# A change to a kernel

A Trainium2 kernel in raw Bass. Each change is traced through the code before it is run; then its result is given, and at the end why.

## The inputs

From the reference program:

~~~python
D_MODEL = 1024
BATCH = 1
SEQ = 512
DEPTH = 1
GRID_W = 64
F32 = jnp.float32
EPS = 1e-6
HY_WIDTH = D_MODEL // 4
NA_HEAD_DIM = 64
NA_WIDTH = D_MODEL // 2
NA_HEADS = NA_WIDTH // NA_HEAD_DIM
POOL_WIDTH = D_MODEL // 4
POOL_WINDOWS = (2, 4, 8, 16)
POOL_GROUPS = len(POOL_WINDOWS)
POOL_GROUP_DIM = POOL_WIDTH // POOL_GROUPS
IN_WIDTH = 3 * HY_WIDTH + 3 * NA_WIDTH + POOL_WIDTH
SHORT_CONV = 3
FILTER_EMB = 33
FILTER_BANDS = (FILTER_EMB - 1) // 2
FILTER_HIDDEN = 64
DECAY_FAST = 0.3
DECAY_SLOW = 1.5
DECAY_TARGET = 1e-2
NA_KH_MAX = 8
NA_KW = 16
N_EXPERTS = 16
EC_CAPACITY = 2
EXPERT_FF = 2 * D_MODEL
PLE_DIM = 256
GDN_HEADS = 4
GDN_DK = 128
GDN_DV = 128
CONV_WIDTH = 4
MLSTM_HEADS = 4
MLSTM_DQK = 64
MLSTM_DV = 128
CHUNK = 64
D_FF = -(-(8 * D_MODEL) // (3 * 256)) * 256
GDN_QK = GDN_HEADS * GDN_DK
GDN_V = GDN_HEADS * GDN_DV
ML_QK = MLSTM_HEADS * MLSTM_DQK
ML_V = MLSTM_HEADS * MLSTM_DV
CONV_CH = 2 * GDN_QK + GDN_V
NORM_EPS = 1e-6
def setup_inputs(seed=0):
    out = dict(first_inputs(seed))
    for name, value in second_inputs(seed + 1).items():
        if name != "x":
            out[name + "_2"] = value
    return out
def setup_inputs(seed=0):
    import zlib
    import numpy as np
    out = dict(_drawn_inputs(seed))
    spreads = {}
    factors = {'hy_short_b': 2.855,
     'hy_f_b1': 2.999,
     'hy_f_b2': 3.029,
     'hy_f_freq': 4.141,
     'na_rpb': 3.772,
     'mix_norm_g': 2.669,
     'norm2_g': 4.101,
     'gdn_norm_2': 4.219,
     'ml_i_bias_2': 200.0,
     'ml_norm_2': 3.859,
     'g_ple_2': 136.068,
     'g_ffn_2': 2.78}
    for name, (base, spread) in spreads.items():
        noise = np.random.default_rng([zlib.crc32(name.encode()), seed]).standard_normal(out[name].shape)
        drawn = base * np.exp(spread * noise) if base else spread * noise
        out[name] = __import__('jax').numpy.asarray(drawn.astype(out[name].dtype))
    for name, factor in factors.items():
        out[name] = (out[name] * factor).astype(out[name].dtype)
    return out
~~~

## The kernel

This version passes the check below. Parts that the changes do not touch are left out, as marked.

~~~python
from contextlib import ExitStack
import numpy as np
import concourse.bass as bass
from concourse import mybir
F32 = mybir.dt.float32
F32R = mybir.dt.float32r
ACT = mybir.ActivationFunctionType
ALU = mybir.AluOpType
AX = mybir.AxisListType
P = 128
D = 1024
L = 512
NT = L // P
KD = D // P
EPS = 1e-6
HY, NAW, PW = D // 4, D // 2, D // 4
NH, HD = 8, 64
# ... lines 18 to 22 left out
NKEY = KC * ROWS
# ... lines 24 to 31 left out
GH, DK = 4, 128
# ... lines 33 to 40 left out
R = 4
WCH = 2048
MSLOT = 4096
N_IN1, N_OUT1 = 10, 4
N_QKV, N_ASIDE, N_SG, N_BR = 12, 12, 16, 4
U_GATES = 4
U_MV = N_QKV + 1
# ... lines 48 to 60 left out
C_PG = C_PLE + N_PLE
# ... lines 62 to 83 left out
N_ROW = 656
SHARED = {
# ... lines 86 to 94 stand in the diff
    "act_squares": (("xhi_made", 8), ("xsq_made", 4), ("psq_made", 2), ("nsq_made", 4), ("n2sq_made", 4), ("osq_made", 2), ("mixhi_made", 8)),
    "dve_squares": (("xlo_made", 8), ("hsq_made", 2), ("oTlo_made", 8), ("mixlo_made", 8)),
    "act_steps": (("decay_made", 4), ("fh_made", 2), ("va_copied", 7), ("z_copied", 4), ("pmix_copied", 2), ("rs_made", 8),
        ("ot_copied", 4), ("h2_first", 1), ("lg_exp", 1), ("h2_made", 3), ("gates_copied", 1), ("beta_made", 1), ("glog_made", 1), ("eg_made", 1),
# ... lines 99 to 113 left out
def program(nc, A, out):
    ctx = ExitStack()
    with ctx:
        arena_at = -(-nc.sbuf_base // 32) * 32
        arena = ctx.enter_context(nc.sbuf_tensor("arena", [P, 53200], F32))
        bank = [ctx.enter_context(nc.psum_tensor(f"bank{i}", [P, 512], F32)) for i in range(6)]
# ... lines 120 to 123 left out
        def S(name):
            sem = SHARED_AT[name][0] if name in SHARED_AT else name
            if sem not in named:
                named[sem] = ctx.enter_context(nc.semaphore(sem))
            return named[sem]
        def nth(name, n):
            return SHARED_AT[name][1] + n if name in SHARED_AT else n
# ... lines 131 to 138 left out
        def rounded(name, start, n):
            return nc.alloc_sbuf_tensor_at(name, [P, n], F32R, offset=arena_at + 4 * start)[:, :]
        x_res = view(0, NT, D)
        hT = view(4096, KD, L)
        ident = view(8192, P)
        ones = view(8320, P)
        utri = view(8448, P)
# ... lines 146 to 151 left out
        B = 11024 + WCH * R
# ... lines 153 to 202 left out
        bias = view(B + 27648, 3, NH * NKEY)
# ... lines 204 to 241 left out
        qkv = view(B + 4096, 12, L)
        gzT = view(B + 10240, 4, L)
        moT = view(B + 12288, 4, L)
# ... lines 245 to 247 left out
        GS = B + 19472
# ... lines 249 to 251 left out
        beta = view(GS + 256, NT, 4)
        gg = view(GS + 272, NT, 4)
        lf = view(GS + 288, NT, 4)
        ip = view(GS + 304, NT, 4)
        gc = view(GS + 320, NT, 4)
        eg = view(GS + 336, NT, 4)
        ebg = view(GS + 352, NT, 4)
# ... lines 259 to 263 left out
        T0 = B + 20480
        def tmp(i, n=1):
            return view(T0 + 512 * i, 512 * n)
# ... lines 267 to 273 left out
            def wait(self, n=None):
                self.eng.wait_ge(S(self.name), self.n if n is None else n)
# ... lines 276 to 296 left out
        blk = grow[:, 0:7 * P].rearrange("p (l c) -> p l c", c=P)
        maT = view(T0, 4, 512)
# ... lines 299 to 305 left out
        moff = [tmp(20), tmp(21)]
        xw = [tmp(22), tmp(23)]
        tin = view(0, 4, 512)
        tit = view(2048, 4, 512)
        wneg = view(B + 8192, 4, 512)
        vnew = [tmp(20), tmp(21)]
        state = tmp(22)
        egl = gsm[:, 0:16]
# ... lines 314 to 320 stand in the diff
        mvbank = [bank[5], bank[7], bank[0], bank[1]]
        l2bank = [bank[4], bank[6]]
        hhi = [rounded(f"input_rounded{k}", 4096 + 512 * k, L) for k in range(KD)]
        wlo = [rounded(f"weight_rest{i}", 11024 + WCH * i, WCH) for i in range(R)]
        def unit_chunk(j):
            return C_RING + (j - U_RING) // 2
        def unit_raw(j):
# ... lines 328 to 333 stand in the diff
        ahi = [rounded(f"hidden_rounded{k}", B + 512 * k if k < 8 else B + 13312 + 512 * k, L) for k in range(NFT)]
        fsilu = [view(B + 16384 + 512 * i, 512) for i in range(2)]
# ... lines 336 to 359 left out
        def norm_squares(act, norm, ready, step):
            for i in range(NT + 1):
# ... lines 362 to 367 left out
                if i:
                    act.wait_ge(S("norm_var"), NT * norm + i)
                    v = nstat[norm][:, i - 1:i]
                    act.activation(v, v, ACT.Sqrt).then_inc(S("norm_sd"), 1)
        def norm_var(dve, norm, i):
            dve.wait_ge(S("norm_sq"), NT * norm + i + 1)
            v = nstat[norm][:, i:i + 1]
            dve.tensor_scalar(v, v, 1.0 / D, EPS, ALU.mult, ALU.add).then_inc(S("norm_var"), 1)
# ... lines 376 to 391 left out
        def split_turn_act(act, norm, gain):
            for k in range(KD):
                act.wait_ge(S("norm_turned"), KD * (norm - N3) + k + 1)
                act.activation(hhi[k], bank[6 + k % 2][:, :], ACT.Copy, scale=col(gain, k)).then_inc(S("norm_ta"), 1)
        def split_turn_dve(dve, norm, gain):
            for k in range(KD):
                dve.wait_ge(S("norm_ta"), KD * (norm - N3) + k + 1)
                dve.scalar_tensor_tensor(out=hlo[k], in0=bank[6 + k % 2][:, :], scalar=col(gain, k),
                                         in1=hhi[k], op0=ALU.mult, op1=ALU.subtract).then_inc(S("norm_tv"), 1)
# ... lines 401 to 409 left out
        def second_pool(pool):
            pool.wait_ge(S("y_part"), NP * NFC)
            pool.memset(mv.rearrange("p i (h d) -> p (i h) d", d=129)[:, :, 128:129], 1.0).then_inc(S("mv_one"), 1)
# ... lines 413 to 433 stand in the diff
                    mm(b, wh[:, k, :], chlo[k], start=False, stop=False)
                    last = mm(b, wh[:, k, :], hhi[k], start=False, stop=k == KD - 1)
                if ks[-1] == KD - 1:
                    last.then_inc(S("unit_done"), 1)
# ... lines 438 to 450 stand in the diff
                for j in range(2):
                    pe.wait_ge(S("ulo_made"), j + 1)
                    wl = unit_lo(j).rearrange("p (k n) -> p k n", n=P)
                    for k in range(KD):
                        last = mm(bank[j][:, :], wl[:, k, :], hhi[k], start=False, stop=k == KD - 1)
                    last.then_inc(S("unit_done"), 1)
            def value_half(s, q):
# ... lines 458 to 464 stand in the diff
                    mm(b, chlo[k][:, t], wh, start=k == 0, stop=False)
                    mm(b, hhi[k][:, t], wl, start=False, stop=False)
                    last = mm(b, hhi[k][:, t], wh, start=False, stop=k == KD - 1)
                    if k == KD - 1 and i < NT - 1:
                        last.then_inc(S("mv_filled"), 1)
                if q == 1:
                    last.then_inc(S("unit_done"), 1)
            def aside(j):
                v, half = j // 2, j % 2
                if half == 0:
                    if v >= 2:
                        pe.wait_ge(S("aside_out"), v - 1)
                    elif v == 0:
                        pe.wait_ge(S("l2_sd"), 8)
# ... lines 479 to 484 stand in the diff
            for i in range(NT):
                last = mm(bank[7][:, P * i:P * i + P], r13[:, i:i + 1].to_broadcast([P, P]), ident, start=True, stop=True)
# ... lines 487 to 489 left out
            for u in range(4, N_QKV):
                pe.wait_ge(S("cv_done"), nth("cv_done", u - 3))
                unit_products(qkv_unit(u), bank[u % 4][:, :])
                if u == 4:
                    pe.wait_ge(S("gates_copied"), nth("gates_copied", 1))
# ... lines 495 to 521 stand in the diff
                    pe.wait_ge(S("mv_copied"), NT)
                for h in range(4):
                    mm(hv(bank[0], h), gg[:, n, h:h + 1].to_broadcast([P, P]), utri, start=True, stop=True)
# ... lines 525 to 527 left out
                for h in range(4):
                    mm(hv(bank[2], h), qkv[:, 4 + h, t], qkv[:, h, t], start=True, stop=True)
                for h in range(4):
                    last = mm(hv(bank[3], h), qkv[:, 4 + h, t], qkv[:, 4 + h, t], start=True, stop=True)
# ... lines 532 to 537 stand in the diff
                for j in range(3 if n < 3 else 1):
                    aside(2 + 3 * n + j)
            for n in range(4):
                pe.wait_ge(S("tt_made"), n + 1)
                if n == 0:
                    pe.wait_ge(S("prep_done"), nth("prep_done", 4))
                if n >= 2:
                    pe.wait_ge(S("t_made"), n - 1)
# ... lines 546 to 548 left out
            def x_of(u):
                n = u % 4
                pe.wait_ge(S("moff_made"), u + 1)
                pe.wait_ge(S("t_made"), u - 3)
# ... lines 553 to 556 left out
                last.then_inc(S("x_filled"), 1)
            x_of(4)
            for u in range(4, 28):
# ... lines 560 to 563 left out
                if u >= 6:
                    pe.wait_ge(S("tt_made"), u - 1)
# ... lines 566 to 570 left out
                if u < 24:
                    pe.wait_ge(S("tt_made"), u + 1)
                    pe.wait_ge(S("t_made"), u - 1)
# ... lines 574 to 581 left out
            for n in range(4):
                pe.wait_ge(S("tt_made"), 25 + n)
                if n == 0:
                    pe.wait_ge(S("aside_out"), N_ASIDE)
                if n:
                    pe.wait_ge(S("w_made"), nth("w_made", n))
# ... lines 588 to 590 left out
            pe.wait_ge(S("w_made"), nth("w_made", 4))
            pe.wait_ge(S("st_made"), 1)
            for n in range(4):
# ... lines 594 to 599 left out
                pe.wait_ge(S("vn_made"), nth("vn_made", n + 1))
                if n >= 2:
                    pe.wait_ge(S("oa_made"), nth("oa_made", n - 1))
# ... lines 603 to 611 left out
            pe.wait_ge(S("gg_made"), 4)
            pe.wait_ge(S("oa_made"), nth("oa_made", 4))
# ... lines 614 to 652 left out
            for br in range(2):
# ... lines 654 to 667 left out
                for f in range(8 * br, 8 * br + 8):
# ... lines 669 to 673 left out
                    wh = bhi[c % 2].rearrange("p (k n) -> p k n", n=512)
# ... lines 675 to 683 left out
            for j in range(4):
                n, kk = divmod(j, 2)
                pe.wait_ge(S("blo_made"), nth("blo_made", 4 + j + 1))
                wh = bhi[j % 2].rearrange("p (k n) -> p k n", n=512)
# ... lines 688 to 702 left out
            pe.wait_ge(S("out2_added"), nth("out2_added", 8))
            norm_turn_pe(pe, turn, N4)
            def up_tile(c, parts, f2, done):
                for which in range(2):
                    pe.wait_ge(S("wlo_made"), parts + which)
                    wh = whi[(c + which) % R].rearrange("p (k n) -> p k n", n=256)
# ... lines 709 to 725 left out
            for n in range(2):
                for d in range(6):
# ... lines 728 to 732 left out
                    wh = whi[c % R].rearrange("p (k n) -> p k n", n=512)
# ... lines 734 to 745 left out
            pe.wait_ge(S("down_added"), nth("down_added", 4))
            wait_chunk(pe, C_PLE)
            w = slot(C_PLE).rearrange("p (k n) -> p k n", n=1024)
            for u in range(8):
                i, n = u // 2, u % 2
                if u >= 4:
                    pe.wait_ge(S("pw_made"), nth("pw_made", u - 3))
# ... lines 753 to 756 left out
            pe.wait_ge(S("pw_made"), nth("pw_made", 8))
            norm_turn_pe(pe, turn, N5)
            pe.wait_ge(S("down_added"), nth("down_added", 8))
            for i in range(NT):
                t = slice(P * i, P * i + P)
                for n in range(2):
                    u = 2 * i + n
                    if u >= 4:
                        pe.wait_ge(S("pg_copied"), nth("pg_copied", u - 3))
                    for k in range(KD):
# ... lines 767 to 769 left out
                        wh = whi[(C_PG + j) % R].rearrange("p (k n) -> p k n", n=512)
# ... lines 771 to 776 left out
        def second_dve(dve, own):
            stt = dve.scalar_tensor_tensor
            tt = dve.tensor_tensor
            ts = dve.tensor_scalar
# ... lines 781 to 787 stand in the diff
                    .then_inc(S("norm_tv"), 1)
            rest_unit(0)
            rest_unit(1)
            dve.wait_ge(S("gfirst_in"), 16)
# ... lines 792 to 797 stand in the diff
            own(ts(veps, r1b, EPS, None, ALU.mult))
            own.wait()
            dve.wait_ge(S("norm_sq"), NT)
            stt(out=r13, in0=s3, scalar=1.0 / D, in1=veps, op0=ALU.mult, op1=ALU.add).then_inc(S("norm_var"), NT)
# ... lines 802 to 820 stand in the diff
                            op0=ALU.mult, op1=ALU.add))
# ... lines 822 to 829 stand in the diff
                    g3 = bank[6][:, 0:64].rearrange("p (i g) -> p i g", g=16)
                    own(tt(out=gate, in0=g3, in1=r13.unsqueeze(2).to_broadcast([P, NT, 16]), op=ALU.mult))
# ... lines 832 to 836 left out
                    stt(out=gl_, in0=gx, scalar=-1.0, in1=gx, op0=ALU.mult, op1=ALU.max).then_inc(S("gabs_made"), 1)
                if u == 6:
# ... lines 839 to 841 left out
                    stt(out=gg, in0=gg, scalar=-1.0, in1=ea.unsqueeze(1).to_broadcast([P, NT, 4]), op0=ALU.mult,
                        op1=ALU.mult).then_inc(S("gg_made"), 1)
                    stt(out=lf, in0=gx[:, :, 4:8], scalar=0.0, in1=gl_[:, :, 4:8], op0=ALU.min, op1=ALU.subtract)\
# ... lines 845 to 863 stand in the diff
                ps = bank[6 + v % 2][:, :]
                dve.wait_ge(S("unit_done"), U_ASIDE + v + 1)
                if v < 2:
                    last = stt(out=mq[:, v, :], in0=ps, scalar=MQ ** -0.5, in1=rrow, op0=ALU.mult, op1=ALU.mult)
                elif v < 4:
                    last = tt(out=mk[:, v - 2, :], in0=ps, in1=rrow, op=ALU.mult)
                elif v < 8:
                    last = tt(out=gzT[:, v - 4, :], in0=ps, in1=rrow, op=ALU.mult)
                else:
                    last = tt(out=moT[:, v - 8, :], in0=ps, in1=rrow, op=ALU.mult)
                last.then_inc(S("aside_out"), 1)
                rest_unit(U_ASIDE + v + 2)
            def gate_scale(f):
                b = bank[(4 + f % 2) if f < 4 else (7, 2)[f % 2]]
                dve.wait_ge(S("unit_done"), U_SG + f + 1)
                tt(out=sg[f], in0=b[:, :], in1=rrow, op=ALU.mult).then_inc(S("sg_scaled"), 1)
                rest_unit(U_SG + f + 2)
            def h3(v):
                return v.rearrange("p (h c) -> p h c", c=P)
            def per_token(v, n):
# ... lines 884 to 889 stand in the diff
                dve.wait_ge(S("gb_filled"), nth("gb_filled", n + 1))
                own(tt(out=h3(dec), in0=h3(bank[0][:, :]), in1=per_token(gc, n), op=ALU.subtract))
                own(tt(out=edec[:, n, :], in0=h3(bank[0][:, :])[:, :, P - 1], in1=gc[:, n, :], op=ALU.subtract))
# ... lines 893 to 906 left out
                own(tt(out=h3(kbg[:, n, :]), in0=h3(bank[4][:, :]), in1=per_token(ebg, n), op=ALU.mult))
                own(tt(out=h3(kdc[:, n, :]), in0=h3(bank[4][:, :]), in1=per_token(edec, n), op=ALU.mult))
# ... lines 909 to 920 stand in the diff
                tt(out=tit[:, n, :], in0=tit[:, n, :], in1=bank[2 + n % 2][:, :], op=ALU.subtract).then_inc(S("tt_made"), 1)
                if u % 4 == 3:
                    aside_scale(6 + (u - 7) // 4)
            dve.wait_ge(S("w_filled"), nth("w_filled", 4))
            dve.memset(state, 0.0).then_inc(S("st_made"), 1)
            for n in range(4):
                dve.wait_ge(S("vn_filled"), nth("vn_filled", n + 1))
                dve.tensor_copy(vnew[n % 2], bank[7][:, :]).then_inc(S("vn_made"), 1)
# ... lines 929 to 937 left out
            def head_var(br):
# ... lines 939 to 943 left out
                ts(hs, hs, 1.0 / P, EPS, ALU.mult, ALU.add).then_inc(S("ovar_made"), 1)
# ... lines 945 to 956 left out
            def mix_tile(f):
# ... lines 958 to 961 left out
                if f < 8:
                    tt(out=m, in0=sg[f], in1=ps, op=ALU.mult).then_inc(S("br_used"), 1)
                else:
                    own(tt(out=sg[f], in0=sg[f], in1=ps, op=ALU.mult))
                    own.wait()
                    tt(out=m, in0=m, in1=sg[f], op=ALU.add).then_inc(S("br_used"), 1)
# ... lines 968 to 987 left out
            for h in range(MH):
# ... lines 989 to 997 left out
                dve.wait_ge(S("me_made"), nth("me_made", h + 1))
# ... lines 999 to 1074 left out
            for c in range(N_OUT2 // 2):
                for i in range(NT):
                    dve.wait_ge(S("out2_filled"), 4 * c + i + 1)
                    xs = x_res[:, i, 512 * c:512 * c + 512]
                    tt(out=xs, in0=xs, in1=outbank[c][i][:, :], op=ALU.add).then_inc(S("out2_added"), 1)
# ... lines 1080 to 1116 left out
            def add_down(n, i):
                xs = x_res[:, i, 512 * n:512 * n + 512]
                tt(out=xs, in0=xs, in1=bank[4 * (1 - n) + i][:, :], op=ALU.add).then_inc(S("down_added"), 1)
# ... lines 1120 to 1129 left out
            def gate_rests(j):
                dve.wait_ge(S("whi_made"), NFT + 12 + j + 1)
                s = (C_PG + j) % R
                tt(out=wlo[s], in0=slot(C_PG + j), in1=whi[s], op=ALU.subtract).then_inc(S("wlo_made"), 1)
# ... lines 1134 to 1144 left out
            dve.wait_ge(S("pw_made"), nth("pw_made", 8))
            dve.wait_ge(S("pT_in"), 32)
            for i in range(NT):
                for n in range(2):
                    u = 2 * i + n
                    dve.wait_ge(S("pg_copied"), nth("pg_copied", u + 1))
# ... lines 1151 to 1154 left out
                    tt(out=xs, in0=xs, in1=g, op=ALU.add).then_inc(S("pg_added"), 1)
# ... lines 1156 to 1159 left out
        def second_act(act, own):
            fn = act.activation
            def round_unit(j):
                if j >= N_UNITS:
                    return
                if j < U_RING:
                    act.wait_ge(S("first_units_in"), 16)
# ... lines 1167 to 1174 stand in the diff
            def first_square(i):
                act.wait_ge(S("sc_added"), 8 * (NP - 1) + 2 * i + 4)
# ... lines 1177 to 1182 left out
            act.wait_ge(S("gain_made"), 1)
            for k in range(KD):
# ... lines 1185 to 1190 stand in the diff
                    act.wait_ge(S("norm_sq"), i)
                fn(view(T0 + 11264, D), kept[i], ACT.Square, accum_out=stat[:, 316 + i:317 + i])\
                    .then_inc(S("norm_sq"), 1)
            act.wait_ge(S("norm_var"), NT)
            fn(r_both, r_both, ACT.Sqrt).then_inc(S("norm_sd"), NT)
            def keep_tile(i):
                act.wait_ge(S("r_made"), 1)
                fn(kept[i], kept[i], ACT.Copy, scale=r1b[:, i:i + 1]).then_inc(S("x_first"), 1)
# ... lines 1199 to 1219 stand in the diff
                    act.wait_ge(S("rows_in"), 48)
                    own(fn(ea, row("alog"), ACT.Exp))
# ... lines 1222 to 1247 stand in the diff
                act.wait_ge(*((S("mv_filled"), i + 1) if i < NT - 1 else (S("unit_done"), U_MV + 4)))
# ... lines 1249 to 1254 stand in the diff
                    act.wait_ge(S("prep_done"), nth("prep_done", n))
                act.wait_ge(S("dec_ready"), n + 1)
                fn(egb, bank[0][:, :], ACT.Exp).then_inc(S("dec_made"), 1)
                fn(dec, dec, ACT.Exp).then_inc(S("dec_made"), 1)
                fn(edec[:, n, :], edec[:, n, :], ACT.Exp).then_inc(S("dec_made"), 1)
                for v in ((0, 1), (2, 3), (4,), (5,))[n]:
                    round_unit(U_ASIDE + v + 2)
            for n in range(4):
                act.wait_ge(S("t_filled"), n + 1)
                fn(tin[:, n, :], bank[4 + n % 2][:, :], ACT.Copy).then_inc(S("t_made"), 1)
            def x_out(u):
                n = u % 4
                act.wait_ge(S("x_filled"), u - 3)
                if u >= 6:
                    act.wait_ge(S("tc_filled"), u - 5)
                fn(xw[n % 2], bank[n % 2][:, :], ACT.Copy).then_inc(S("x_made"), 1)
            x_out(4)
            for u in range(4, 28):
# ... lines 1273 to 1275 left out
                if u < 24:
                    act.wait_ge(S("t_filled"), u + 1)
                    fn(tin[:, n, :], bank[4 + n % 2][:, :], ACT.Copy).then_inc(S("t_made"), 1)
                if u % 4 == 2:
                    round_unit(U_ASIDE + 6 + (u - 6) // 4 + 2)
            def gate_out(f):
                round_unit(U_SG + f + 2)
                act.wait_ge(S("sg_scaled"), f + 1)
                fn(sg[f], sg[f], ACT.Sigmoid).then_inc(S("sg_made"), 1)
            for n in range(4):
                act.wait_ge(S("w_filled"), nth("w_filled", n + 1))
                fn(wneg[:, n, :], bank[6][:, :], ACT.Copy, scale=-1.0).then_inc(S("w_made"), 1)
# ... lines 1288 to 1298 stand in the diff
                if br:
                    act.wait_ge(S("ob_made"), nth("ob_made", 16))
                    act.wait_ge(S("ovar_made"), nth("ovar_made", 1))
                else:
                    act.wait_ge(S("oa_made"), nth("oa_made", 4))
                fn(view(B + 8192, 2048), (oa, ob)[br].rearrange("p i d -> p (i d)"), ACT.Square).then_inc(S("osq_made"), 1)
            def head_roots(br):
                act.wait_ge(S("ovar_made"), nth("ovar_made", br + 1))
                hs = hstat[:, 16 * br:16 * br + 16]
                fn(hs, hs, ACT.Sqrt).then_inc(S("osd_made"), 1)
            def turned_out(u):
                act.wait_ge(S("oT_gated"), u + 1)
                fn(oThi[u], (gzT, moT)[u // 4][:, u % 4, :], ACT.Copy).then_inc(S("oT_made"), 1)
            def round_branch(j):
                if j == 0:
                    act.wait_ge(S("unit_done"), U_SG + 15)
# ... lines 1315 to 1322 left out
                fn(bhi[j % 2], slot(c), ACT.Copy).then_inc(S("bhi_made"), 1)
            def round_mixed(k):
                act.wait_ge(S("br_used"), nth("br_used", 8 + k + 1))
                fn(mixhi[k], mixed[:, k, :], ACT.Copy).then_inc(S("mixhi_made"), 1)
            for h in range(MH):
                act.wait_ge(S("mx_made"), 4 * h + 4)
                fn(expo, expo, ACT.Exp, scale=-1.0).then_inc(S("me_made"), 1)
# ... lines 1330 to 1349 left out
            act.wait_ge(S("unit_done"), N_UNITS)
# ... lines 1351 to 1360 left out
            def round_weights(c, loads):
                for which in range(2):
                    act.wait_ge(S(f"chunk_in{(c + which) % R}"), loads * 16)
                    fn(whi[(c + which) % R], slot(c + which), ACT.Copy).then_inc(S("whi_made"), 1)
            def up_silu(f2, filled, made):
                act.wait_ge(S("up_filled"), filled)
                act.wait_ge(S("act_made"), made)
                fn(fsilu[f2], bank[f2][:, :], ACT.Silu).then_inc(S("fsilu_made"), 1)
# ... lines 1369 to 1376 left out
            def round_down(n, d):
                j = 6 * n + d
                if n == 0:
                    for k in range(4 * d, min(4 * d + 4, NFT)):
# ... lines 1381 to 1383 left out
                        fn(ahi[k], actT[:, k, :], ACT.Copy).then_inc(S("ahi_made"), 1)
# ... lines 1385 to 1578 left out
        def _(pe):
            mm = nc.tensor.matmul
            turn = nc.tensor.transpose
            def proj(u):
# ... lines 1583 to 1585 left out
                wh = phi[c % 2].rearrange("p (k n) -> p k n", n=256)
# ... lines 1587 to 1928 left out
        def _(dve):
            own = Own(dve, "dve_own")
            stt = dve.scalar_tensor_tensor
# ... lines 1932 to 2407 left out
def tables():
# ... lines 2409 to 2434 left out
    blk = np.zeros((P, 7, P), f)
# ... lines 2436 to 2438 left out
    return dict(blk=blk, cosm=cosm, sinm=sinm, consts=consts.astype(f), invc=inv.reshape(P, 2 * L), mask=mask, pos=pos,
                deltas=deltas, wk=wk, negt=-t[:, 0], iota=np.arange(CAP, dtype=f))
def lay_out(a):
# ... lines 2442 to 2455 left out
    qkv = chunks(np.concatenate([gq, gk, gv], 1), P)
# ... lines 2457 to 2537 left out
~~~

## The check

Each version is built for the chip and then run in the instruction-level simulator with its race detector on. The run must end, and the outputs must be finite and agree with the reference within bounds. A version can fail by a data race, a semaphore race, a deadlock, NaN or inf, wrong values, a read of memory that it has not written, or a refusal by the build. The simulator fills memory that was never written with NaN and refuses most reads of bytes that still belong to an earlier tile.

## Change 1, to the kernel above

~~~diff
--- before.py
+++ after.py
@@ -86,9 +86,9 @@
     "pe_tiles": (("proj_filled", 20), ("s_filled", 8), ("out1_filled", 8), ("w_filled", 4), ("vn_filled", 4), ("mb_filled", 4)),
     "pe_turns": (("pt_filled", 16), ("l2_filled", 8), ("gb_filled", 4), ("oa_filled", 4), ("ms_filled", 4), ("ple_filled", 8)),
     "pe_parts": (("pv_filled", 8), ("kk_filled", 4), ("sk_filled", 3), ("mo_filled", 4)),
-    "dve_tiles": (("conv_done", 6), ("s_made", 8), ("out1_added", 8), ("cv_done", 12), ("l2_done", 8), ("vn_made", 4), ("br_used", 16), ("out2_added", 8), ("down_added", 8), ("pg_added", 8)),
+    "dve_tiles": (("conv_done", 6), ("s_made", 8), ("out1_added", 8), ("cv_done", 12), ("vn_made", 4), ("br_used", 16), ("out2_added", 8), ("down_added", 8), ("pg_added", 8)),
     "dve_parts": (("proj_scaled", 6), ("neg_made", 8), ("xg_made", 4), ("prep_done", 4), ("ob_made", 16)),
-    "act_tiles": (("proj_copied", 6), ("p_made", 32), ("qk_copied", 12), ("l2_sq", 8), ("w_made", 4), ("oa_made", 4), ("me_made", 4), ("oT_made", 8), ("pw_made", 8), ("pg_copied", 8)),
+    "act_tiles": (("proj_copied", 6), ("p_made", 32), ("qk_copied", 12), ("w_made", 4), ("oa_made", 4), ("me_made", 4), ("oT_made", 8), ("pw_made", 8), ("pg_copied", 8)),
     "dve_variances": (("var1_made", 1), ("hvar_made", 2), ("nvar_made", 1), ("n2var_made", 1),
         ("ovar_made", 2)),
     "act_roots": (("sd1_made", 1), ("hsd_made", 2), ("nsd_made", 1), ("n2sd_made", 1), ("osd_made", 2)),
@@ -314,7 +314,8 @@
         hlo = [rounded(f"input_rest{k}", T0 + 512 * k, L) for k in range(KD)]
         chlo = [rounded(f"mix_rest{k}", B + 512 * k, L) for k in range(KD)]
         first_lo = rounded("first_rest_units", T0, WCH)
-        unit_hi = [rounded("unit_rounded0", T0 + 12288, WCH // 2), rounded("unit_rounded1", B + 15360, WCH // 2)]
+        unit_rounded = [rounded("unit_rounded0", T0 + 12288, WCH // 2), rounded("unit_rounded1", B + 15360, WCH // 2),
+                        rounded("unit_rounded2", T0 + 2048, WCH // 2), rounded("unit_rounded3", T0 + 3072, WCH // 2)]
         rrow = view(B + 19968, L)
         gT = view(T0 + 2048, L)
         kept = [view(T0 + 4096 + o, D) for o in (0, 1024, 2048, 5120)]
@@ -328,6 +329,9 @@
             return first_half(view(T0, WCH), j) if j < U_RING else first_half(slot(unit_chunk(j)), j % 2)
         def unit_lo(j):
             return first_half(first_lo, j) if j < U_RING else first_half(wlo[unit_chunk(j) % R], j % 2)
+        unit_after = {2: 6, 3: 7, 4: 8, 5: 9, 6: 10, 8: 11, 9: 12, 10: 13, 11: 14}
+        def unit_hi(j):
+            return unit_rounded[j if j < 4 else j % 2]
         def qkv_unit(u):
             return u if u < U_GATES else u + 1
         whi = [rounded(f"weight_rounded{i}", T0 + 4096 + WCH * i, WCH) for i in range(R)]
@@ -413,21 +417,23 @@
             pool.wait_ge(S("xg_made"), nth("xg_made", NT))
             pool.dma_start(blk, A["blk"]).then_inc(S("gfirst_in"), 16)
             pool.wait_ge(S("gfirst_in"), 32)
-            pool.wait_ge(S("prep_done"), nth("prep_done", 4))
-            for l in range(7):
-                for n in range(4):
-                    u = 4 * l + n
-                    if u >= 2:
-                        pool.wait_ge(S("x_filled" if u - 2 >= 4 else "t_made"), u - 2 - 3 if u - 2 >= 4 else u - 1)
-                    pool.tensor_tensor(out=moff[n % 2].rearrange("p (h c) -> p h c", c=P),
-                                       in0=maT[:, n, :].rearrange("p (h c) -> p h c", c=P),
-                                       in1=blk[:, l, :].unsqueeze(1).to_broadcast([P, 4, P]), op=ALU.mult)\
-                        .then_inc(S("moff_made"), 1)
+            def by_head(v):
+                return v.rearrange("p (h c) -> p h c", c=P)
+            def off_diagonal(out_, n, l):
+                pool.tensor_tensor(out=by_head(out_), in0=by_head(maT[:, n, :]), in1=blk[:, l, :].unsqueeze(1).to_broadcast([P, 4, P]),
+                                   op=ALU.mult).then_inc(S("moff_made"), 1)
+            for n in range(4):
+                pool.wait_ge(S("prep_done"), nth("prep_done", n + 1))
+                off_diagonal(tit[:, n, :], n, 0)
+            for u in range(4, 28):
+                if u >= 6:
+                    pool.wait_ge(S("x_filled"), u - 5)
+                off_diagonal(moff[u % 2], u % 4, u // 4)
         def second_pe(pe, mm, turn):
             def unit_products(j, b, ks=range(KD)):
                 if ks[0] == 0:
                     pe.wait_ge(S("ulo_made"), j + 1)
-                wh = unit_hi[j % 2].rearrange("p (k n) -> p k n", n=P)
+                wh = unit_hi(j).rearrange("p (k n) -> p k n", n=P)
                 wl = unit_lo(j).rearrange("p (k n) -> p k n", n=P)
                 for k in ks:
                     mm(b, wl[:, k, :], hhi[k], start=k == 0, stop=False)
@@ -438,13 +444,13 @@
             def first_pair():
                 for j in range(2):
                     pe.wait_ge(S("uhi_made"), j + 1)
-                    wh = unit_hi[j].rearrange("p (k n) -> p k n", n=P)
+                    wh = unit_hi(j).rearrange("p (k n) -> p k n", n=P)
                     pe.wait_ge(S("norm_tv"), j + 1)
                     for k in range(KD):
                         pe.wait_ge(S("norm_ta"), k + 1)
                         mm(bank[j][:, :], wh[:, k, :], hhi[k], start=k == 0, stop=False)
                 for j in range(2):
-                    wh = unit_hi[j].rearrange("p (k n) -> p k n", n=P)
+                    wh = unit_hi(j).rearrange("p (k n) -> p k n", n=P)
                     for k in range(KD):
                         pe.wait_ge(S("norm_tv"), k + 1)
                         mm(bank[j][:, :], wh[:, k, :], chlo[k], start=False, stop=False)
@@ -458,7 +464,9 @@
                 j, k = U_MV + s, 2 * s + q
                 if q == 0:
                     pe.wait_ge(S("ulo_made"), j + 1)
-                wh = unit_hi[j % 2].rearrange("p (k n) -> p k n", n=512)[:, q, :]
+                    if s == 0:
+                        pe.wait_ge(S("cv_done"), nth("cv_done", 10))
+                wh = unit_hi(j).rearrange("p (k n) -> p k n", n=512)[:, q, :]
                 wl = unit_lo(j).rearrange("p (k n) -> p k n", n=512)[:, q, :]
                 for i in range(NT):
                     b, t = mvbank[i][:, :], slice(P * i, P * i + P)
@@ -479,6 +487,14 @@
                     else:
                         pe.wait_ge(S("mv_copied"), 2)
                 unit_products(U_ASIDE + v, bank[6 + v % 2][:, :], range(4 * half, 4 * half + 4))
+            def l2_sum(t):
+                pe.wait_ge(S("l2_sq"), nth("l2_sq", t + 1))
+                if t >= 2:
+                    pe.wait_ge(S("l2_sd"), t - 1)
+                if t == 1:
+                    pe.wait_ge(S("gc_copied"), 1)
+                    pe.wait_ge(S("eg_made"), nth("eg_made", 1))
+                mm(l2bank[t % 2][:, :], ones, tmp(t % 2), start=True, stop=True).then_inc(S("l2_filled"), 1)
             first_pair()
             unit_products(2, bank[2][:, :])
             pe.wait_ge(S("r_made"), 1)
@@ -495,27 +511,26 @@
                     for i in range(NT):
                         last = turn(bank[6][:, 16 * i:16 * i + 16], gT[0:16, P * i:P * i + P], ident[0:16, 0:16])
                     last.then_inc(S("gates_filled"), 1)
-            pe.wait_ge(S("gg_made"), 2)
-            mm(bank[6][:, 64:80], utri, gg.rearrange("p n h -> p (n h)"), start=True, stop=True).then_inc(S("gc_filled"), 1)
-            for t in range(8):
-                pe.wait_ge(S("l2_sq"), nth("l2_sq", t + 1))
-                if t >= 2:
-                    pe.wait_ge(S("l2_sd"), t - 1)
-                if t == 1:
-                    pe.wait_ge(S("gc_copied"), 1)
-                    pe.wait_ge(S("eg_made"), nth("eg_made", 1))
-                    pe.wait_ge(S("cv_done"), nth("cv_done", 10))
-                mm(l2bank[t % 2][:, :], ones, tmp(t % 2), start=True, stop=True).then_inc(S("l2_filled"), 1)
-                if t:
-                    value_half((t - 1) // 2, (t - 1) % 2)
+                if u == 7:
+                    pe.wait_ge(S("gg_made"), 2)
+                    mm(bank[6][:, 64:80], utri, gg.rearrange("p n h -> p (n h)"), start=True, stop=True)\
+                        .then_inc(S("gc_filled"), 1)
+                if u >= 8:
+                    l2_sum(u - 8)
+            for t in range(4, 8):
+                l2_sum(t)
+                value_half(t - 4, 0)
+                if t < 7:
+                    value_half(t - 4, 1)
             value_half(3, 1)
             aside(0)
             aside(1)
             pe.wait_ge(S("l2_done"), nth("l2_done", 8))
-            pe.wait_ge(S("cv_silu"), 12)
             pe.wait_ge(S("beta_made"), nth("beta_made", 1))
             for n in range(4):
                 t = slice(P * n, P * n + P)
+                if n == 0:
+                    pe.wait_ge(S("cv_silu"), 8)
                 if n:
                     pe.wait_ge(S("prep_done"), nth("prep_done", n))
                 if n == 0:
@@ -532,6 +547,8 @@
                 last.then_inc(S("kk_filled"), 1)
                 for h in range(4):
                     turn(hv(bank[4], h), qkv[:, 4 + h, t], ident)
+                if n == 0:
+                    pe.wait_ge(S("cv_silu"), 12)
                 for h in range(4):
                     last = turn(hv(bank[5], h), qkv[:, 8 + h, t], ident)
                 last.then_inc(S("kv_turned"), 1)
@@ -781,7 +798,7 @@
             def rest_unit(j):
                 if j < N_UNITS:
                     dve.wait_ge(S("uhi_made"), j + 1)
-                    tt(out=unit_lo(j), in0=unit_raw(j), in1=unit_hi[j % 2], op=ALU.subtract).then_inc(S("ulo_made"), 1)
+                    tt(out=unit_lo(j), in0=unit_raw(j), in1=unit_hi(j), op=ALU.subtract).then_inc(S("ulo_made"), 1)
             for k in range(KD):
                 dve.wait_ge(S("norm_ta"), k + 1)
                 stt(out=chlo[k], in0=bank[k][:, :], scalar=gcol[:, k:k + 1], in1=hhi[k], op0=ALU.mult, op1=ALU.subtract)\
@@ -792,6 +809,7 @@
             for i in range(NT):
                 tt(out=kept[i], in0=x_res[:, i, :], in1=grow, op=ALU.mult).then_inc(S("xg_made"), 1)
             s1, s3 = stat[:, 312:316], stat[:, 316:320]
+            rest_unit(2)
             dve.wait_ge(S("first_sq"), NT)
             own(ts(r1b, s1, 1.0 / D, EPS, ALU.mult, ALU.add))
             own.wait()
@@ -802,19 +820,26 @@
             dve.wait_ge(S("norm_sd"), NT)
             dve.reciprocal(r_both, r_both).then_inc(S("r_made"), 1)
             dve.wait_ge(S("r_made"), 1)
-            rest_unit(2)
             rest_unit(3)
+            rest_unit(4)
+            rest_unit(5)
             dve.wait_ge(S("rrow_filled"), 1)
             own(dve.tensor_copy(rrow, bank[7][:, :]))
             own.wait()
             def rb(name):
                 return row(name).unsqueeze(1).to_broadcast([P, NT, 4])
+            def l2_scale(t):
+                dve.wait_ge(S("l2_sd"), t + 1)
+                own(dve.reciprocal(tmp(2 + t % 2), tmp(2 + t % 2)))
+                own.wait()
+                stt(out=qkv[:, t, :], in0=qkv[:, t, :], scalar=DK ** -0.5 if t < 4 else 1.0, in1=tmp(2 + t % 2),
+                    op0=ALU.mult, op1=ALU.mult).then_inc(S("l2_done"), 1)
             for u in range(N_QKV):
                 ps = bank[u % 4]
                 dve.wait_ge(S("unit_done"), qkv_unit(u) + 1)
                 tt(out=ps[:, :], in0=ps[:, :], in1=rrow, op=ALU.mult).then_inc(S("q_scaled"), 1)
-                if u >= 2:
-                    rest_unit(qkv_unit(u) + 2)
+                if u in unit_after:
+                    rest_unit(unit_after[u])
                 dve.wait_ge(S("qk_copied"), nth("qk_copied", u + 1))
                 for j in (1, 2):
                     own(stt(out=qkv[:, u, j:L], in0=ps[:, 0:L - j], scalar=col(f"cw{3 - j}", u), in1=qkv[:, u, j:L],
@@ -822,8 +847,6 @@
                     own.wait()
                 stt(out=qkv[:, u, 3:L], in0=ps[:, 0:L - 3], scalar=col("cw0", u), in1=qkv[:, u, 3:L],
                     op0=ALU.mult, op1=ALU.add).then_inc(S("cv_done"), 1)
-                if u == 3:
-                    rest_unit(U_GATES + 2)
                 if u == 4:
                     dve.wait_ge(S("gates_filled"), nth("gates_filled", 1))
                     dve.wait_ge(S("rows_in"), 48)
@@ -845,19 +868,18 @@
                         .then_inc(S("gg_made"), 1)
                     dve.wait_ge(S("gg_made"), 2)
                     dve.engine_nop().then_inc(S("gg_made"), 2)
-            dve.wait_ge(S("gc_filled"), nth("gc_filled", 1))
-            dve.wait_ge(S("eg_made"), nth("eg_made", 1))
-            dve.tensor_copy(gc.rearrange("p n h -> p (n h)"), bank[6][:, 64:80]).then_inc(S("gc_copied"), 1)
-            dve.wait_ge(S("beta_made"), nth("beta_made", 1))
-            own(tt(out=ebg, in0=eg, in1=beta, op=ALU.mult))
-            for t in range(8):
-                dve.wait_ge(S("l2_sd"), t + 1)
-                own(dve.reciprocal(tmp(2 + t % 2), tmp(2 + t % 2)))
-                own.wait()
-                stt(out=qkv[:, t, :], in0=qkv[:, t, :], scalar=DK ** -0.5 if t < 4 else 1.0, in1=tmp(2 + t % 2),
-                    op0=ALU.mult, op1=ALU.mult).then_inc(S("l2_done"), 1)
-                if t >= 2 and t % 2 == 0:
-                    rest_unit(U_MV + t // 2 - 1 + 2)
+                if u == 8:
+                    dve.wait_ge(S("gc_filled"), nth("gc_filled", 1))
+                    dve.wait_ge(S("eg_made"), nth("eg_made", 1))
+                    dve.tensor_copy(gc.rearrange("p n h -> p (n h)"), bank[6][:, 64:80]).then_inc(S("gc_copied"), 1)
+                    dve.wait_ge(S("beta_made"), nth("beta_made", 1))
+                    own(tt(out=ebg, in0=eg, in1=beta, op=ALU.mult))
+                if u >= 9:
+                    l2_scale(u - 9)
+            for t in range(3, 8):
+                l2_scale(t)
+                if t >= 5:
+                    rest_unit(U_MV + t - 5 + 2)
             rest_unit(U_MV + 3 + 2)
             dve.wait_ge(S("l2_done"), nth("l2_done", 8))
             def aside_scale(v):
@@ -884,6 +906,10 @@
                 return v[:, n, :].unsqueeze(2).to_broadcast([P, 4, P])
             def every_head(m):
                 return m.unsqueeze(1).to_broadcast([P, 4, P])
+            def first_level(n):
+                dve.wait_ge(S("moff_made"), n + 1)
+                tt(out=h3(tit[:, n, :]), in0=every_head(ident), in1=h3(tit[:, n, :]), op=ALU.subtract)\
+                    .then_inc(S("tt_made"), 1)
             dve.wait_ge(S("x_kept"), 16 * NT)
             for n in range(4):
                 t = slice(P * n, P * n + P)
@@ -909,12 +935,12 @@
                 own(tt(out=h3(vbt[:, n, :]), in0=h3(bank[5][:, :]), in1=per_token(beta, n), op=ALU.mult))
                 own.wait()
                 dve.engine_nop().then_inc(S("prep_done"), 1)
-                for v in ((0, 1), (2, 3), (4,), (5,))[n]:
+                if n:
+                    first_level(n - 1)
+                for v in ((0, 1), (2, 3), (4,), ())[n]:
                     aside_scale(v)
-            for n in range(4):
-                dve.wait_ge(S("moff_made"), n + 1)
-                tt(out=h3(tit[:, n, :]), in0=every_head(ident), in1=h3(moff[n % 2]), op=ALU.subtract)\
-                    .then_inc(S("tt_made"), 1)
+            first_level(3)
+            aside_scale(5)
             for u in range(4, 28):
                 n = u % 4
                 dve.wait_ge(S("tc_filled"), u - 3)
@@ -1167,8 +1193,9 @@
                 else:
                     c = unit_chunk(j)
                     act.wait_ge(S(f"chunk_in{c % R}"), 16 * (c // R + 1))
-                    act.wait_ge(S("unit_done"), j - 1)
-                fn(unit_hi[j % 2], unit_raw(j), ACT.Copy).then_inc(S("uhi_made"), 1)
+                    if j >= 4:
+                        act.wait_ge(S("unit_done"), j - 1 if j >= 6 else j - 3)
+                fn(unit_hi(j), unit_raw(j), ACT.Copy).then_inc(S("uhi_made"), 1)
             round_unit(0)
             round_unit(1)
             own(fn(stat[:, 344:345], ones[:, 0:1], ACT.Sqrt))
@@ -1185,6 +1212,8 @@
                 act.wait_ge(S("norm_turned"), k + 1)
                 fn(hhi[k], bank[k][:, :], ACT.Copy, scale=gcol[:, k:k + 1]).then_inc(S("norm_ta"), 1)
             first_square(NT - 1)
+            round_unit(2)
+            round_unit(3)
             for i in range(NT):
                 act.wait_ge(S("xg_made"), nth("xg_made", i + 1))
                 if i:
@@ -1199,21 +1228,40 @@
             def conv_silu(u):
                 act.wait_ge(S("cv_done"), nth("cv_done", u + 1))
                 fn(qkv[:, u, :], qkv[:, u, :], ACT.Silu).then_inc(S("cv_silu"), 1)
-            round_unit(2)
-            round_unit(3)
+            round_unit(4)
+            round_unit(5)
+            def l2_square(t):
+                if t >= 2:
+                    act.wait_ge(S("l2_filled"), nth("l2_filled", t - 1))
+                fn(tmp(t % 2), qkv[:, t, :], ACT.Square).then_inc(S("l2_sq"), 1)
+            def l2_root(t):
+                act.wait_ge(S("l2_filled"), nth("l2_filled", t + 1))
+                if t >= 2:
+                    act.wait_ge(S("l2_done"), nth("l2_done", t - 1))
+                fn(tmp(2 + t % 2), l2bank[t % 2][:, :], ACT.Sqrt, bias=EPS).then_inc(S("l2_sd"), 1)
+                if t + 2 < 8:
+                    l2_square(t + 2)
             for u in range(N_QKV):
-                if u >= 2:
-                    round_unit(qkv_unit(u) + 2)
+                if u in unit_after:
+                    round_unit(unit_after[u])
+                if u == 3:
+                    act.wait_ge(S("unit_done"), U_GATES + 1)
+                    fn(gT, bank[5][:, :], ACT.Copy).then_inc(S("gates_copied"), 1)
                 act.wait_ge(S("q_scaled"), u + 1)
                 fn(qkv[:, u, :], bank[u % 4][:, :], ACT.Copy, scale=col("cw3", u)).then_inc(S("qk_copied"), 1)
-                if u >= 2:
+                if 2 <= u < 10:
                     conv_silu(u - 2)
                 if 1 <= u < 1 + NT:
                     keep_tile(u - 1)
-                if u == 3:
-                    act.wait_ge(S("unit_done"), U_GATES + 1)
-                    fn(gT, bank[5][:, :], ACT.Copy).then_inc(S("gates_copied"), 1)
-                    round_unit(U_GATES + 2)
+                if u == 7:
+                    act.wait_ge(S("gc_filled"), nth("gc_filled", 1))
+                    fn(eg.rearrange("p n h -> p (n h)"), bank[6][:, 64:80], ACT.Exp).then_inc(S("eg_made"), 1)
+                if u == 8:
+                    act.wait_ge(S("cv_silu"), 7)
+                    l2_square(0)
+                    l2_square(1)
+                if u >= 9:
+                    l2_root(u - 9)
                 if u == 5:
                     act.wait_ge(S("gabs_made"), nth("gabs_made", 1))
                     fn(beta, gate[:, :, 0:4], ACT.Sigmoid).then_inc(S("beta_made"), 1)
@@ -1222,26 +1270,10 @@
                     own(fn(gl_, gl_, ACT.Exp, scale=-1.0))
                     own.wait()
                     fn(gl_, gl_, ACT.Ln, bias=1.0).then_inc(S("glog_made"), 1)
-            act.wait_ge(S("gc_filled"), nth("gc_filled", 1))
-            fn(eg.rearrange("p n h -> p (n h)"), bank[6][:, 64:80], ACT.Exp).then_inc(S("eg_made"), 1)
-            conv_silu(10)
-            conv_silu(11)
-            act.wait_ge(S("cv_silu"), 12)
-            def l2_square(t):
-                if t >= 2:
-                    act.wait_ge(S("l2_filled"), nth("l2_filled", t - 1))
-                fn(tmp(t % 2), qkv[:, t, :], ACT.Square).then_inc(S("l2_sq"), 1)
-            l2_square(0)
-            l2_square(1)
-            for t in range(8):
-                act.wait_ge(S("l2_filled"), nth("l2_filled", t + 1))
-                if t >= 2:
-                    act.wait_ge(S("l2_done"), nth("l2_done", t - 1))
-                fn(tmp(2 + t % 2), l2bank[t % 2][:, :], ACT.Sqrt, bias=EPS).then_inc(S("l2_sd"), 1)
-                if t + 2 < 8:
-                    l2_square(t + 2)
-                if t >= 2 and t % 2 == 0:
-                    round_unit(U_MV + t // 2 - 1 + 2)
+            for t in range(3, 8):
+                l2_root(t)
+                if t >= 5:
+                    round_unit(U_MV + t - 5 + 2)
             round_unit(U_MV + 3 + 2)
             act.wait_ge(S("mv_one"), 1)
             for i in range(NT):
@@ -1249,6 +1281,8 @@
                 fn(mv[:, i, :].rearrange("p (h d) -> p h d", d=129)[:, :, 0:128],
                    mvbank[i][:, :].rearrange("p (h d) -> p h d", d=P), ACT.Copy, scale=r13[:, i:i + 1])\
                     .then_inc(S("mv_copied"), 1)
+            for u in range(8, N_QKV):
+                conv_silu(u)
             for n in range(4):
                 act.wait_ge(S("gb_filled"), nth("gb_filled", n + 1))
                 if n:
@@ -1288,11 +1322,13 @@
             for n in range(4):
                 act.wait_ge(S("oa_filled"), nth("oa_filled", n + 1))
                 fn(oa[:, n, :], bank[n % 2][:, :], ACT.Copy).then_inc(S("oa_made"), 1)
+                if n == 0:
+                    act.wait_ge(S("aside_out"), N_ASIDE)
+                    fn(gzT, gzT, ACT.Silu).then_inc(S("head_gates1"), 1)
                 gate_out(n)
-            act.wait_ge(S("aside_out"), N_ASIDE)
-            fn(moT, moT, ACT.Sigmoid).then_inc(S("head_gates2"), 1)
+                if n == 1:
+                    fn(moT, moT, ACT.Sigmoid).then_inc(S("head_gates2"), 1)
             gate_out(4)
-            fn(gzT, gzT, ACT.Silu).then_inc(S("head_gates1"), 1)
             act.wait_ge(S("mcol_filled"), nth("mcol_filled", 1))
             fn(emcol.rearrange("p i h -> p (i h)"), bank[2][:, 16:32], ACT.Exp, scale=-1.0).then_inc(S("em_made"), 1)
             def head_squares(br):
~~~

### Trace

1. Hunks in order.
 - SHARED: `l2_done` and `l2_sq` leave `dve_tiles` and `act_tiles`.
 - `unit_rounded`: two slots become four (new ones at T0+2048 and T0+3072); `unit_hi(j)` and `unit_after` are added.
 - Pool: level 0 goes into `tit`, released per `prep_done`.
 - PE: `l2_sum` is interleaved with u=8..11, the value halves move, and `cv_silu` waits split into 8 and 12.
 - DVE: `rest_unit` calls move, `l2_scale` and `first_level` are interleaved, `aside_scale(5)` comes later.
 - ACT: rounding is earlier; squares and roots are interleaved; silus 8..11 move after the `mv` copies; the head gates swap order.

2. Shared counts. Each shared semaphore needs its members incremented in list order. `cv_done` 10, 11 and 12 now mix with `l2_done` 1.., and `qk_copied` 10.. with `l2_sq` 3... With the two names removed, `S` gives each its own semaphore and `nth(name, n)` returns n. Remaining order: `gates_copied` (u=3), `beta_made`, `glog_made` (u=5), `eg_made` (u=7), as listed. Closed.

3. Is every unit rounded once? Before the loop: 0..5. `unit_after` gives 6,7,8,9,10 at u=2..6 and 11..14 at u=8..11. Then t=5,6,7 give 13+t-5+2 = 15,16,17, and the last call gives 18. Both engines use this order, so `uhi_made` and `ulo_made` counts equal j+1.

4. Slot reuse. Units 0..3 use slots 0..3. Unit 4 takes slot 0 and waits `unit_done` 1; unit 5 takes slot 1 and waits 2; unit 6 waits 5, so unit 4 is done; unit 14 waits 13, so unit 12 is done. PE waits `ulo_made` before each product, so the DVE read of that slot is also over. Slot 2 (T0+2048..3072) overlaps `gT` (T0+2048..2560). `gT` is written after `unit_done` 5, two units after unit 2 finished. `first_lo` ends at T0+2048 and `kept` starts at T0+4096. The junk buffer of `first_square` is on left-out lines; the lines in view give no overlap.

5. Deadlock around early rounding. DVE `rest_unit(4)` waits `uhi_made` 5, where ACT needs `unit_done` 1; of `ulo_made`, `first_pair` needs only 1 and 2. At u=3 ACT `round_unit(7)` waits `unit_done` 6. PE makes that at u=4 from `cv_done` 1 and `ulo_made` 6, before it waits `gates_copied`. ACT then copies the gates. No cycle. At u=6 ACT waits `unit_done` 9, which PE reaches at u=7 before `gg_made` 2, so DVE u=6 can go on to make `gg_made`.

6. The l2 chain.
 - u=8: ACT makes `l2_sq` 1 and 2; PE runs `l2_sum(0)`.
 - u=9: PE `l2_sum(1)` needs `gc_copied`, from DVE u=8, whose `eg_made` came at ACT u=7. ACT root 0 gives `l2_sd` 1; DVE scales tile 0.
 - u=11: PE `l2_sum(3)` needs `l2_sq` 4 and `l2_sd` 2, both from ACT u=10 or earlier; ACT root 2 needs `l2_done` 1 from DVE u=9.
 - t=5: ACT `round_unit(15)` needs `unit_done` 14, from `value_half(0, 1)` at PE t=4.
 - t=7: `value_half(3, 0)` needs `ulo_made` 17, from DVE t=6.
 - `round_unit(18)` needs `unit_done` 17, from `value_half(3, 1)`.
 All satisfied.

7. Does `l2_square(7)` read `qkv[:, 7, :]` too soon, when ACT waited only `cv_silu` 7? Silu 7 is issued at u=9. Square 7 is issued in root 5, after `l2_filled` 6. That came from a sum which waited `l2_sq` 6, an increment of an ACT instruction issued after silu 7. The Trainium skill calls the ScalarE queue strict FIFO and says engine-attached updates fire on completion, so that round trip covers silu 7.

8. Banks. Value halves use 5, 7, 0 and 1. `cv_done` 10 frees 0 and 1; bank 5 is freed by `gates_copied`; bank 7 was copied by DVE under own-wait before the loop. `l2bank` is 4 and 6; bank 6 is freed by `gc_copied` and `eg_made` before `l2_sum(1)`. Aside 0 on bank 6 waits `l2_sd` 8.
 In prep n=0 PE writes banks 2 and 3 with only `cv_silu` 8 awaited. Could DVE still read them for u=10 and 11? PE already waited `l2_done` 8, and DVE scaled tile 7 after `cv_done` 12, with own-waits between. Ordered, since the Vector queue is FIFO too.

9. Values. Turns of `qkv[:, 8 + h, t]` follow `cv_silu` 12. ACT issues silus 8..11 after the `mv` copies and before its `gb_filled` wait, so PE is not blocked in a circle.

10. Pool. Off-diagonals n=0..3 write `tit` after `prep_done` n+1. `tit` covers words 2048..4096, formerly x; DVE waits `x_kept` before any `prep_done`, so Pool inherits the order. `maT` is computed on left-out lines; `own.wait()` stands right before the `prep_done` nop. DVE `first_level(n)` waits `moff_made` n+1 and updates in place. For u≥4 the count is u+1, what `x_of` waits for: 5 at u=4, 28 at u=27. `moff` reuse at u=6 waits `x_filled` 1, from u=4. GpSimd touches only SBUF here. `prep_done` 4 does not depend on `first_level(3)`, and `first_level(0)` needs only `prep_done` 1. No cycle.

11. Asides. `aside_scale(5)` follows `first_level(3)`; PE makes v=5 in prep n=3 from `aside_out` 4 and `ulo_made` 23 (rest 22 at v=3). Rest 24 needs `uhi_made` 25, from ACT prep n=3. Fine.

12. Head gates. ACT waits `aside_out` 12 at n=0, then silu on `gzT`, and sigmoid on `moT` at n=1. DVE's asides end at u=27, before the work ACT is then following. The names are distinct in the printed lines; whether they share a counter is left out.

13. Forecast. Nothing printed fails. The riskiest new access is PE writing banks 2 and 3 after only `cv_silu` 8, closed by `pe.wait_ge(S("l2_done"), nth("l2_done", 8))`. Doubt remains over unseen tenants of T0+2048..4096 and the swapped head-gate counters. A pass is expected.

Verdict before the run: it passes the check (chance of passing: 77 in 100).

### Result

The version passed the check. It also gave the right result on a Trainium2 chip.

## Why change 1 passed

A near version deadlocked:

~~~text
DeadlockException: Deadlock detected!
simulate(): machine quiescent with 39 timeline(s) still parked — deadlock:
  core 0 I-3259: parked on SemWait { wait: SyncWait { sync_type: semaphore, id: 166, ant_name: Some("act_tiles"), wait_mode: sem_ge_imm, wait_value: Some(51), wait_reg: None }, receive_overhead_ns: 29 }
  core 0 I-508: parked on SemWait { wait: SyncWait { sync_type: semaphore, id: 128, ant_name: Some("unit_done"), wait_mode: sem_ge_imm, wait_value: Some(12), wait_reg: None }, receive_overhead_ns: 0 }
[cut]
~~~

From that version to this one:

~~~diff
--- before.py
+++ after.py
@@ -87,7 +87,7 @@
     "pe_turns": (("pt_filled", 16), ("l2_filled", 8), ("gb_filled", 4), ("oa_filled", 4), ("ms_filled", 4), ("ple_filled", 8)),
     "pe_parts": (("pv_filled", 8), ("kk_filled", 4), ("sk_filled", 3), ("mo_filled", 4)),
-    "dve_tiles": (("conv_done", 6), ("s_made", 8), ("out1_added", 8), ("cv_done", 12), ("l2_done", 8), ("vn_made", 4), ("br_used", 16), ("out2_added", 8), ("down_added", 8), ("pg_added", 8)),
+    "dve_tiles": (("conv_done", 6), ("s_made", 8), ("out1_added", 8), ("cv_done", 12), ("vn_made", 4), ("br_used", 16), ("out2_added", 8), ("down_added", 8), ("pg_added", 8)),
     "dve_parts": (("proj_scaled", 6), ("neg_made", 8), ("xg_made", 4), ("prep_done", 4), ("ob_made", 16)),
-    "act_tiles": (("proj_copied", 6), ("p_made", 32), ("qk_copied", 12), ("l2_sq", 8), ("w_made", 4), ("oa_made", 4), ("me_made", 4), ("oT_made", 8), ("pw_made", 8), ("pg_copied", 8)),
+    "act_tiles": (("proj_copied", 6), ("p_made", 32), ("qk_copied", 12), ("w_made", 4), ("oa_made", 4), ("me_made", 4), ("oT_made", 8), ("pw_made", 8), ("pg_copied", 8)),
     "dve_variances": (("var1_made", 1), ("hvar_made", 2), ("nvar_made", 1), ("n2var_made", 1),
         ("ovar_made", 2)),
~~~

The place where it could most easily have broken is the shared counter. `l2_square(0)` is now issued at u=8, before `qk_copied` 10 to 12, and `l2_done` 1 now comes before `cv_done` 11 and 12. A shared count means what its name says only if members increment in list order; that rule comes from the code, where `nth` returns `SHARED_AT[name][1] + n`. The new `act_tiles` and `dve_tiles` lines, without the two names, keep it right: `S` then makes separate semaphores and `nth` returns n.

The near version kept them listed. There `l2_sq` starts after 6 + 32 + 12 = 50, so `l2_sum(0)` waits for 51, the printed `act_tiles` value. After u=8 the counter holds 38 + 9 + 2 = 49. PE stops at unit_done 10, while ACT at u=9 needs unit_done 11 in `round_unit(12)` and DVE needs 11 as well. Nothing can add the missing two, so the machine goes quiescent. I-3259 is thus likely the wait of `l2_sum(0)`. The message does not name I-508's engine; its unit_done 12 is also beyond the 10 reached.

The second pairing, `l2_done` among `cv_done`, was not run alone.

The trace in hindsight. The forecast was right. Step 2 decided it: separate semaphores for `l2_sq` and `l2_done`.

Step 2, "`qk_copied` 10.. with `l2_sq` 3..": false, since `l2_sq` 1 and 2 already precede `qk_copied` 10. Also "`cv_done` 10, 11 and 12 now mix": `cv_done` 10 precedes `l2_done` 1; only 11 and 12 mix.

Step 11, "PE makes v=5 in prep n=3 from `aside_out` 4": its first half, `aside(10)`, is issued with that wait in n=2; only `aside(11)` is in n=3.

Step 4, "PE waits `ulo_made` before each product": not in `first_pair`, whose first products wait only `uhi_made`, `norm_tv` and `norm_ta`. Its `ulo_made` waits still come before `unit_done` 1 and 2, so the conclusion on slot reuse holds.

Steps 4, 10 and 12 rested partly on left-out lines: the junk buffer, `maT` and the head-gate counters. The pass, in the simulator and with right results on a chip, leaves no failure shown from them.

To carry over. When a change interleaves two stages that increment members of one shared, offset semaphore, recount its value at the first wait on the later member, and check that every earlier member's increments come before it.
